# A change to a kernel

A Trainium2 kernel in Tile. Each change is traced through the code before it is run; then its result is given, and at the end why.

## The inputs

From the reference program:

~~~python
D_MODEL = 2048
BATCH = 1
SEQ = 256
DEPTH = 2
N_A_LAYERS = DEPTH // 2
N_B_LAYERS = DEPTH - N_A_LAYERS
MEM_LEN = 256
MEM_HEADS = 4
MEM_HEAD_DIM = 128
MEM_WIDTH = MEM_HEADS * MEM_HEAD_DIM
MIX_WIDTH = D_MODEL
POOL_WIDTH = MIX_WIDTH - MEM_WIDTH
POOL_WINDOWS = (2, 4, 8, 16)
N_POOL_GROUPS = len(POOL_WINDOWS)
POOL_GROUP = POOL_WIDTH // N_POOL_GROUPS
DIFF_HEAD_DIM = 64
DIFF_V_DIM = 2 * DIFF_HEAD_DIM
DIFF_HEADS = POOL_WIDTH // DIFF_V_DIM
DIFF_QK_WIDTH = DIFF_HEADS * DIFF_HEAD_DIM
DIFF_V_WIDTH = DIFF_HEADS * DIFF_V_DIM
KV_WIDTH = 2 * DIFF_QK_WIDTH + DIFF_V_WIDTH
ROPE_THETA = 500000.0
ROPE_DIM = DIFF_HEAD_DIM // 4
D_FF = 4 * D_MODEL
Q_BLOCK = 128
EPS = 1e-6
NEG_INF = -1e30
kernel_name = 'yoco_pool_diffattn_memory_hybrid'
_drawn_inputs = setup_inputs
def setup_inputs(seed: int = 0) -> dict:
    key = jax.random.key(seed)
    ks = jax.random.split(key, 20)
    f32 = jnp.float32
    def nrm(k, shape, scale):
        return jax.random.normal(k, shape, f32) * scale
    def gain(k, shape, noise=0.02):
        return 1.0 + noise * jax.random.normal(k, shape, f32)
    return {
        'x': nrm(ks[0], (BATCH, SEQ, D_MODEL), 1.0),
        'mem': nrm(ks[1], (BATCH, MEM_LEN, D_MODEL), 1.0),
        'mix_norm': gain(ks[2], (DEPTH, D_MODEL)),
        'w_in': nrm(ks[3], (DEPTH, D_MODEL, MIX_WIDTH), D_MODEL ** -0.5),
        'w_out': nrm(ks[4], (DEPTH, MIX_WIDTH, D_MODEL), 0.5 * MIX_WIDTH ** -0.5),
        'mem_norm': gain(ks[5], (DEPTH, D_MODEL)),
        'w_mem_kv': nrm(ks[6], (DEPTH, D_MODEL, 2 * MEM_WIDTH), D_MODEL ** -0.5),
        'mem_q_norm': gain(ks[7], (DEPTH, MEM_HEAD_DIM)),
        'mem_k_norm': gain(ks[8], (DEPTH, MEM_HEAD_DIM)),
        'ffn_norm': gain(ks[9], (DEPTH, D_MODEL)),
        'w_ff1': nrm(ks[10], (DEPTH, D_MODEL, D_FF), D_MODEL ** -0.5),
        'w_ff2': nrm(ks[11], (DEPTH, D_FF, D_MODEL), 0.5 * D_FF ** -0.5),
        'pool_w': nrm(ks[12], (N_A_LAYERS, N_POOL_GROUPS, POOL_GROUP, POOL_GROUP), POOL_GROUP ** -0.5),
        'pool_scale': gain(ks[13], (N_A_LAYERS, POOL_WIDTH), 0.1),
        'kv_norm': gain(ks[14], (D_MODEL,)),
        'w_kv': nrm(ks[15], (D_MODEL, KV_WIDTH), D_MODEL ** -0.5),
        'k_norm': gain(ks[16], (DIFF_HEAD_DIM,)),
        'q_norm': gain(ks[17], (N_B_LAYERS, DIFF_HEAD_DIM)),
        'diff_lambda': nrm(ks[18], (N_B_LAYERS, 4, DIFF_HEAD_DIM), 0.1),
        'subln_norm': gain(ks[19], (N_B_LAYERS, DIFF_V_DIM)),
    }
def setup_inputs(seed=0):
    import zlib
    import numpy as np
    out = dict(_drawn_inputs(seed))
    spreads = {}
    factors = {'mix_norm': 6.318,
     'mem_norm': 8.0,
     'mem_q_norm': 8.0,
     'mem_k_norm': 8.0,
     'ffn_norm': 3.539,
     'kv_norm': 8.0,
     'k_norm': 8.0,
     'q_norm': 8.0,
     'subln_norm': 8.0}
    for name, (base, spread) in spreads.items():
        noise = np.random.default_rng([zlib.crc32(name.encode()), seed]).standard_normal(out[name].shape)
        drawn = base * np.exp(spread * noise) if base else spread * noise
        out[name] = __import__('jax').numpy.asarray(drawn.astype(out[name].dtype))
    for name, factor in factors.items():
        out[name] = (out[name] * factor).astype(out[name].dtype)
    return out
~~~

## The kernel

This version passes the check below. Parts that the changes do not touch are left out, as marked.

~~~python
import math
from contextlib import ExitStack
import numpy as np
import concourse.bass as bass
import concourse.tile as tile
from concourse import mybir
from concourse._compat import with_exitstack
F32 = mybir.dt.float32
F32R = mybir.dt.float32r
BF16 = mybir.dt.bfloat16
AF = mybir.ActivationFunctionType
ALU = mybir.AluOpType
AX = mybir.AxisListType
PSUM = bass.MemoryType.PSUM
P = 128
T = 256
NK = 16
HEADS = 12
EPS = 1e-6
LAM_INIT = 0.8 - 0.6 * math.exp(-0.3)
NH = 725
NBLK = 5800
SLOTS, AHEAD, LOADS, KOFF, RAWS = 6, 3, 3, 2, 4
LAG = 4
CN = 0.5 ** (1.0 / 3.0)
LNC = math.log(CN)
G_MIX, G_MEM, G_FFN, G_KV = 0, 32, 64, 96
G_PS, G_MQ, G_MK, G_QN, G_KN, G_SUB = 112, 124, 126, 128, 129, 130
G_QR, G_KR = 131, 163
NPAR = 195
C_ID, C_MASK, C_COS, C_SIN, C_INV = 0, 128, 256, 288, 320
NCST = 336
NLAM = 256
WIN = (2, 4, 8, 16)
class Nothing:
    def _same(self, *a, **k):
        return self
    __call__ = __getattr__ = __getitem__ = __enter__ = _same
    __add__ = __radd__ = __sub__ = __rsub__ = __mul__ = __rmul__ = __floordiv__ = __neg__ = _same
    def __exit__(self, *a):
        return False
class Plan:
    def __init__(self):
        self.entries = []
        self.npos = 0
        self.jobs = []
        self.slabs = []
        self.whole = set()
    def close(self):
        prep = []
        for job in self.jobs:
            if job[0] == "N" and job[1] // 2 in self.whole:
                if job[1] % 2:
                    continue
                job = ("R", job[1] // 2)
            if job[0] == "S" and job[2] == 0:
                prep.insert(max(0, len(prep) - KOFF), ("K", job[1]))
            prep.append(job)
# ... lines 59 to 62 left out
        for p in prep:
            if p[0] == "K":
                self.loads += [("S", p[1], 0), ("S", p[1], 1)]
            elif p[0] == "N" and p[1] % 2 == 0:
                self.loads.append(("N", p[1] // 2))
            elif p[0] == "R":
                self.loads.append(("N", p[1]))
            self.need[p] = len(self.loads) - 1
        rows = sorted(self.loads, key=lambda r: r[0] == "N" and 8 * r[1] + 8 > self.npos)
        self.row = {r: h for h, r in enumerate(rows)}
        of = {}
        pos = 0
        for what in self.entries:
# ... lines 76 to 80 left out
class Feed:
    def __init__(self, tc, wst, wpool, rows, plan, dry):
        self.tc, self.nc, self.wst, self.wpool, self.rows = tc, tc.nc, wst, wpool, rows
# ... lines 84 to 87 left out
        self.raw = {}
# ... lines 89 to 92 left out
        if not dry:
            self.hi = wpool.tile([P, SLOTS * 512], F32R, name="hi_ring")
            self.lo = wpool.tile([P, SLOTS * 512], F32R, name="lo_ring")
            self.busy = [False] * (SLOTS + 2)
            self.at = 0
    def load(self, upto):
        while self.lp < min(upto, len(self.plan.loads)):
# ... lines 100 to 102 left out
            if r[0] == "N":
                n = min(1024, (self.plan.npos - 8 * r[1]) * P)
                t = self.wpool.tile([P, 1024], F32, tag="raw", bufs=RAWS, name=f"raw{h}")
            else:
                self.turn += 1
                c = self.turn % (3 + len(self.more))
                if c > 2:
                    pool, tag = self.more[c - 3]
                    self.lent[r] = tag
                    t = pool.tile([P, 1024], F32, tag=tag, name=f"slab{h}")
                else:
                    t = self.rows.tile([P, 1024], F32, tag="rows", bufs=3, name=f"slab{h}")
                other = self.plan.row[("S", r[1], 1)]
            step = 512 if self.lp == 0 else 1024
            for c in range(0, n, step):
                m = min(step, n - c)
                self.nc.sync.dma_start(t[:, c : c + m], self.wst[h, :, c : c + m])
            if r[0] == "S" and r[2] == 0:
                self.nc.gpsimd.dma_start(
                    t[:, 512:1024], self.wst[other, :, 512:1024], accum_op=ALU.add
# ... lines 123 to 136 left out
        self.at = a + n
        return a
    def _split(self, job, src, n):
# ... lines 140 to 147 left out
        cast = self.nc.scalar.copy(hi, src)
        if self.pp < 2 or job[0] == "S" and job[2] == 0:
            self.tc.keep_in_program_order(cast)
        self.nc.vector.tensor_sub(lo, src, hi.bitcast(F32))
# ... lines 152 to 157 left out
            if not self._split(p, self.raw[("N", p[1])], 2):
                return False
            del self.raw[("N", p[1])]
            return True
        if p[0] == "N":
            r = ("N", p[1] // 2)
            c = p[1] % 2 * 512
            if not self._split(p, self.raw[r][:, c : c + 512], 1):
                return False
            if c:
                del self.raw[r]
            return True
        ra, rb = self.raw[("S", p[1], 0)], self.raw[("S", p[1], 1)]
        t = ra[:, 0:512]
        if p[0] == "K":
            return True
        src, n = ((ra, 2), (t, 1), (rb, 2), (rb, 2))[p[2]]
        if not self._split(p, src, n):
            return False
        if p[2] == 0:
            sub(t, t, ra[:, 512:1024])
        if p[2] == 2:
            two = rb.rearrange("p (a c) -> p a c", a=2)
            add(two, t.unsqueeze(1).to_broadcast([P, 2, 512]), two)
        if p[2] == 3:
            for r in (("S", p[1], 0), ("S", p[1], 1)):
                del self.raw[r]
                self.lent.pop(r, None)
        return True
    def fill(self, job):
        i = self.plan.where[job]
        while self.pp < min(i + 1 + AHEAD, len(self.plan.prep)):
            if not self._prepare(self.plan.prep[self.pp]):
                assert self.pp > i
                break
            self.pp += 1
    def free(self, job):
        for i in self.split.pop(job)[2]:
            self.busy[i] = False
    def skip(self, what):
        if self.dry:
            self.plan.entries.append(what)
        self.pos += what[4]
    def quad(self, what):
        job = ("N", self.pos // 4)
        if self.dry:
            self.plan.entries.append(what)
            if self.pos % 4 == 0:
                self.plan.jobs.append(job)
                if self.rows_whole:
                    self.plan.whole.add(self.pos // 8)
            return Nothing(), Nothing()
        if self.pos // 8 in self.plan.whole:
            job = ("R", self.pos // 8)
            if self.pos % 8 == 0:
                self.fill(job)
            c = self.pos // 4 % 2 * 512
            return tuple(x[:, c : c + 512] for x in self.split[job][:2])
        if self.pos % 4 == 0:
            self.fill(job)
        return self.split[job][:2]
    def block(self, what):
        hi, lo = self.quad(what)
        s = slice(self.pos % 4 * P, self.pos % 4 * P + P)
        return hi[:, s], lo[:, s]
    def used(self, n=1):
        self.pos += n
        if self.dry:
            self.plan.npos = self.pos
        elif (self.pos - 1) // 8 in self.plan.whole:
            if self.pos % 8 == 0:
                self.free(("R", self.pos // 8 - 1))
        elif self.pos % 4 == 0:
            self.free(("N", self.pos // 4 - 1))
    def slab(self, rows):
        if self.dry:
            self.plan.slabs.append(rows)
        self.slab_no += 1
        return self.slab_no - 1
    def job(self, n, j):
        job = ("S", n, j)
        if self.dry:
            self.plan.jobs.append(job)
            return Nothing(), Nothing()
        self.fill(job)
        return self.split[job][:2]
    def job_used(self, n, j):
        if not self.dry:
            self.free(("S", n, j))
STEPS = (1, 2, 3, 4, 6, 7, 8, 10)
NB = 26
PHASES = (
    ("A", 0, 2), ("B", 0, 6), ("A", 2, 11), ("B", 6, 16), ("A", 11, 21), ("B", 16, 26), ("A", 21, 32)
)
LAST = len(PHASES) - 1
def ffn_plan(tiles):
    ready = {}
    for t, what in enumerate(tiles):
        if what[0] == "f" and what[1] % 2:
            ready[what[1] // 2] = t + LAG
    jobs = [(p, i, j) for p, (_, a, b) in enumerate(PHASES) for i in range(a, b) for j in range(4)]
    items = []
    turns = {}
    phase = since = 0
    for t, what in enumerate(tiles):
        room = 2 if phase == 0 or since < 2 else 4
        if room == 4 and since % 2 and what[0] == "f":
            room = 5
        since += 1
        first = len(items)
        while jobs and room and ready[jobs[0][1]] <= t and jobs[0][0] == phase:
            items.append(("s", *jobs.pop(0)))
            room -= 1
            if not jobs or jobs[0][0] != phase:
                items.append(("end", phase))
                if PHASES[phase][2] == NB:
                    turns = {60 + h: h for h in range(4)}
                phase += 1
                since = 0
                break
        if t in turns:
            assert len(items) - first > 2
            items.insert(first + 2, ("turn", turns[t]))
        items.append(what)
    assert not jobs
    return items
class Halves:
    def __init__(self, parts, n=NK // 2):
        self.parts = parts
        self.n = n
    def __getitem__(self, key):
        p, k, *rest = key
        n = self.n
        if isinstance(k, slice):
            h = k.start // n
            k = slice(k.start - n * h, k.stop - n * h)
        else:
            h, k = divmod(k, n)
        return self.parts[h][(p, k, *rest)]
@with_exitstack
def trunk(ctx: ExitStack, tc: tile.TileContext, *args):
    plan = Plan()
    none = Nothing()
    program(none, none, plan, True, *[none] * len(args))
    plan.close()
    program(ctx, tc, plan, False, *args)
    return plan.order
def program(ctx, tc, plan, dry, xT, memT, par, lam, cst, wst, yT):
    nc = tc.nc
    cp = ctx.enter_context(tc.tile_pool(name="cp", bufs=1))
    sp = ctx.enter_context(tc.tile_pool(name="sp", bufs=1))
    wp = ctx.enter_context(tc.tile_pool(name="wp", bufs=1))
    tp = ctx.enter_context(tc.tile_pool(name="tp", bufs=1))
    vp = ctx.enter_context(tc.tile_pool(name="vp", bufs=1))
    pp = ctx.enter_context(tc.tile_pool(name="pp", bufs=1, space=PSUM))
    dp = ctx.enter_context(tc.tile_pool(name="dp", bufs=1, space=bass.MemoryType.DRAM))
    nc.scalar.preload_act_table_set("natural_log_exp_and_others")
    feed = Feed(tc, wst, wp, tp, plan, dry)
    acc = {}
    pend = {}
    now = [0]
    def at(d, fn, rank=0):
        pend.setdefault(now[0] + d, []).append((rank, fn))
    def tick():
        now[0] += 1
        for _, fn in sorted(pend.pop(now[0], []), key=lambda r: r[0]):
            fn()
    def flush():
        while pend:
            tick()
    def vt(name):
        return vp.tile([P, T], F32, tag="v", bufs=6, name=name)
    def bk(tag, name, shape=(P, 512)):
        return pp.tile(list(shape), F32, tag=tag, bufs=1, name=name)
    turnm = [0]
    def mmt(name):
        turnm[0] += 1
        return bk(f"m{(turnm[0] - 1) % 3}", name)
    def stt(out, a, s, b, op0, op1, **kw):
        nc.vector.scalar_tensor_tensor(out=out, in0=a, scalar=s, in1=b, op0=op0, op1=op1, **kw)
    param = cp.tile([P, NPAR], F32, name="param")
    const = cp.tile([P, NCST - P], F32, name="const")
    def in_halves(name):
        return Halves(
            [sp.tile([P, NK // 2, 512], F32R, tag=f"S2{i}", name=f"{name}{i}") for i in "ab"]
        )
    memraw = sp.tile([P, NK, T], F32, tag="S1", name="memraw")
    def resid_part(i, name):
        return sp.tile([P, 4, T], F32, tag=f"resid{i}", name=name)
    resid = Halves([resid_part(i, f"resid{i}") for i in "abcd"], 4)
    gmem = cp.tile([P, NK], F32, name="gmem")
    nc.scalar.dma_start(gmem, par[:, G_MEM : G_MEM + NK])
    def load_mem(k, n):
        nc.sync.dma_start(memraw[:, k : k + n, :], memT[:, k : k + n, :])
    def load_x(k, n):
        nc.sync.dma_start(resid[:, k : k + n, :], xT[:, k : k + n, :])
    load_mem(0, 1)
    if not dry:
# ... lines 356 to 368 left out
    ones_d = cp.tile([P, P], F32, name="ones_d")
    ones_h = cp.tile([P, 2], F32, name="ones_h")
    eps = cp.tile([P, 1], F32, name="eps")
    lnc = cp.tile([P, 1], F32, name="lnc")
    nc.vector.memset(ones_d, 1.0 / 2048)
    ones_r = cp.tile([P, P], F32R, name="ones_r")
# ... lines 375 to 378 left out
    warm = pp.tile([P, P], F32, tag="st", bufs=1, name="warm")
    for _ in range(9):
        nc.tensor.matmul(warm, ones_d, ones_d, start=True, stop=True)
    def gcol(c):
        return param[:, c : c + 1]
    def rsqrt(out, mean):
        l = vt("rs_l")
        nc.scalar.activation(l, mean, AF.Ln, bias=eps)
        h = vt("rs_h")
        nc.scalar.activation(h, l, AF.Exp, bias=lnc, scale=-0.5)
        t = vt("rs_t")
        nc.scalar.activation(t, h, AF.Square)
        t2 = vt("rs_t2")
        stt(t2, mean, EPS, t, ALU.add, ALU.mult)
        stt(out, t2, 3.0 * CN * CN, h, ALU.subtract, ALU.mult, reverse0=True)
    def rough(lns, n):
        w = [cp.tile([P, 16], F32, tag="w8", bufs=8, name="rc")[:, :n] for _ in range(2)]
        for c, v, kw in lns:
            nc.scalar.activation(w[0][:, c], v, AF.Ln, **kw)
        nc.scalar.activation(w[1], w[0], AF.Exp, bias=lnc, scale=-0.5)
        return w[1]
    def rsqrt_cols(out, v, h=None):
        n = v.shape[-1]
        if h is None:
            h = rough([(slice(0, n), v, {})], n)
        w = [cp.tile([P, 16], F32, tag="w8", bufs=8, name="rc")[:, :n] for _ in range(2)]
        nc.vector.tensor_mul(w[0], h, h)
        nc.vector.tensor_mul(w[1], w[0], v)
        stt(out, w[1], 3.0 * CN * CN, h, ALU.subtract, ALU.mult, reverse0=True)
    def stat(name):
        return pp.tile([P, T], F32, tag="st", bufs=1, name=name)
    def split_gain(dst, src, g):
        nc.scalar.activation(dst[:, 0:T], src, AF.Copy, scale=g)
        stt(dst[:, T : 2 * T], src, g, dst[:, 0:T].bitcast(F32), ALU.mult, ALU.subtract)
    def split_plain(dst, src):
        nc.scalar.copy(dst[:, 0:T], src)
        nc.vector.tensor_sub(dst[:, T : 2 * T], src, dst[:, 0:T].bitcast(F32))
    def a_part(ps, w, l, n, ks, xs, first=True, last=True):
        ks = list(ks)
        i = 0
        while i < len(ks):
# ... lines 420 to 424 left out
            for j, k, hi, lo in two:
                nc.tensor.matmul(ps, hi, xs[:, k, :], start=first and j == 0, stop=False)
            for j, k, hi, lo in two:
                nc.tensor.matmul(
                    ps[:, T : 2 * T], lo, xs[:, k, 0:T], start=False,
                    stop=last and j == len(ks) - 1,
                )
            if feed.pos % 4 == 0:
                tick()
    def c_tile(ps, w, l, n, ks, xs):
        for i, k in enumerate(ks):
            hi, lo = feed.block((w, l, k, n, 1))
            nc.tensor.matmul(ps[:, 0:T], hi, xs[:, k, 0:T], start=i == 0, stop=False)
            nc.tensor.matmul(ps[:, 0:T], hi, xs[:, k, T : 2 * T], start=False, stop=False)
            nc.tensor.matmul(ps[:, 0:T], lo, xs[:, k, 0:T], start=False, stop=i == len(ks) - 1)
            feed.used()
            if feed.pos % 4 == 0:
                tick()
    def wide_step(ps, what, xs, k, i=None, w_first=False):
# ... lines 444 to 449 left out
        for t, j in steps:
            a, b = ((xh[t], hi), (xl[t], hi), (xh[t], lo))[j]
            if not w_first:
                a, b = ((xl[t], hi), (xh[t], hi), (xh[t], lo))[j]
            nc.tensor.matmul(ps[t], a, b, start=i == 0 and j == 0, stop=i == NK - 1 and j == 2)
        feed.used(4)
        tick()
    def b_tile(ps, w, l, c, xs):
# ... lines 458 to 465 left out
        for t in range(2):
            for k, (hi, lo) in zip(last, quads):
                xh, xl = (xs[:, k, o + t * P : o + t * P + P] for o in (0, T))
                for j, (a, b) in enumerate(((xl, hi), (xh, hi), (xh, lo))):
                    nc.tensor.matmul(ps[t], a, b, start=False, stop=k == NK - 1 and j == 2)
        for k in last:
            feed.used(4)
            tick()
    def rstd_from(name):
        st = stat("st_" + name)
        parts = tp.tile([P, 2, T], F32R, tag="rowsq", bufs=1, name="parts")
        split_plain(parts.rearrange("p a t -> p (a t)"), acc[name])
        for i in range(2):
            nc.tensor.matmul(st, ones_r, parts[:, i, :], start=i == 0, stop=i == 1)
        r = vp.tile([P, T], F32, tag="r_" + name, name="r_" + name)
        rsqrt(r, st)
        return r
    def columns(name):
# ... lines 484 to 489 left out
        v = cp.tile([P, 2], F32, tag="m2", bufs=12, name="cv")
        nc.vector.tensor_scalar_add(v, st[:, 0:4].rearrange("p (a b) -> p a b", b=2)[:, :, 0], EPS)
        col = cp.tile([P, 2], F32, tag="c_" + name, name="c_" + name)
        rsqrt_cols(col, v)
        col2 = cp.tile([P, 2], F32, tag="d_" + name, name="d_" + name)
        nc.vector.tensor_mul(col2, col, col)
        return col, col2
    def key_rows(ps, cols, d):
        n = 512 // d
        raw = tp.tile([P, 2, 512], F32, tag="rows", bufs=3, name="krow")
        v = vp.tile([P, 2, n], F32, tag="w16", bufs=6, name="kv")
        for t in range(2):
            nc.scalar.activation(raw[:, t, :], ps[t], AF.Copy, scale=cols[0][:, t : t + 1])
            sq = tp.tile([P, 512], F32, tag="rowsq", bufs=1, name="ksq")
# ... lines 504 to 509 left out
        y = vp.tile([P, 2 * n], F32, tag="w16", bufs=6, name="ky")
# ... lines 511 to 516 left out
    def query_rows(ps, cols, d):
        raw = tp.tile([P, 2, 512], F32, tag="rows", bufs=3, name="qrow")
        n = 512 // d
        v = vp.tile([P, 2 * n], F32, tag="w16", bufs=6, name="qv")
        for t in range(2):
            nc.scalar.copy(raw[:, t, :], ps[t])
            sq = tp.tile([P, 512], F32, tag="rowsq", bufs=1, name="qsq")
# ... lines 524 to 533 left out
    def query_scale(v, cols):
        n = v.shape[-1] // 2
        y = vp.tile([P, 2 * n], F32, tag="y16", bufs=3, name="qy")
        rsqrt_cols(y, v)
        for t in range(2):
            nc.vector.tensor_scalar_mul(
                y[:, n * t : n * t + n], y[:, n * t : n * t + n], cols[0][:, t : t + 1]
            )
        return y
    def rope(raw, tabs):
        rows = raw.rearrange("p t (h d) -> p t h d", d=64)
        c, s = (x.rearrange("p (t d) -> p t d", t=2).unsqueeze(2) for x in tabs)
        a = cp.tile([P, 2, 8, 16], F32, tag="rope_a", bufs=1, name="ra")
        b = vp.tile([P, 2, 8, 16], F32, tag="rope_b", bufs=1, name="rb")
# ... lines 548 to 555 left out
    def rope_tables(g, name):
        tabs = []
        for i, c in enumerate((C_COS, C_SIN)):
            t = cp.tile([P, 32], F32, name=f"{name}{i}")
            gb = param[:, g + 16 * i : g + 16 * i + 16].unsqueeze(1).to_broadcast([P, 2, 16])
            nc.vector.tensor_mul(
                t.rearrange("p (a b) -> p a b", a=2),
                const[:, c - P : c - P + 32].rearrange("p (a b) -> p a b", a=2), gb,
            )
            tabs.append(t)
        return tabs
    def turned(raw, i, tag):
        t4 = bk(tag, "tr", (P, 2, T))
        for c in range(2):
            for t in range(2):
                nc.tensor.transpose(
                    t4[:, c, t * P : t * P + P], raw[:, t, (i + c) * P : (i + c) * P + P], ident
                )
        return t4
    def turn_rows(raw, i, dst, g, tag=None):
        nc.scalar.activation(dst, turned(raw, i, tag or ("o" if i else "t")), AF.Copy, scale=g)
    def turn_split(raw, i, dst, g, tag=None):
        t4 = turned(raw, i, tag or ("o" if i else "t"))
        nc.scalar.activation(dst[0], t4, AF.Copy, scale=g)
        stt(dst[1], t4, g, dst[0].bitcast(F32), ALU.mult, ALU.subtract)
    def flat(x, k):
        return x[:, k : k + 2, :].rearrange("p a t -> p (a t)")
    held = {}
    def mem_query(src, gq, cols):
        q = [vp.tile([P, T], F32R, tag="v", bufs=6, name=f"mq{i}") for i in range(2)]
# ... lines 586 to 589 left out
        y = cp.tile([P, 2], F32, tag="m2", bufs=12, name="mq_y")
        def stats():
            held["sums"] = sums
        def sums(st):
            for t in range(2):
                nc.tensor.matmul(
                    st[:, 2 * t : 2 * t + 2], sq[:, t * P : t * P + P], ones_h,
                    start=True, stop=True,
                )
            return lambda: root(st)
        def root(st):
            v2 = cp.tile([P, 2], F32, tag="m2", bufs=12, name="mq_v")
            nc.vector.tensor_mul(v2, st.rearrange("p (a b) -> p a b", b=2)[:, :, 0], cols[1])
            nc.vector.tensor_scalar_add(v2, v2, EPS)
            def scale():
                rsqrt_cols(y, v2)
                nc.vector.tensor_mul(y, y, cols[0])
            at(2, scale)
# ... lines 608 to 610 left out
    def mem_head(q, y, k, v, e, pT, out, lag, tag, o_tag):
        def scores():
# ... lines 613 to 619 left out
            m = cp.tile([P, 2], F32, tag="m2", bufs=12, name="mm_max")
            nc.vector.tensor_reduce(out=m, in_=s, axis=AX.X, op=ALU.max, negate=True)
            nc.vector.tensor_mul(m, m, y)
            z = cp.tile([P, 2], F32, tag="m2", bufs=12, name="mm_sum")
# ... lines 624 to 628 left out
            def norm():
                zr = cp.tile([P, 2], F32, tag="m2", bufs=12, name="mm_rec")
                nc.vector.reciprocal(zr, z)
                for t in range(2):
                    if o_tag == "o":
                        nc.scalar.activation(
                            e[:, t, :], e[:, t, :], AF.Copy, scale=zr[:, t : t + 1]
                        )
                    else:
                        nc.vector.tensor_scalar_mul(e[:, t, :], e[:, t, :], zr[:, t : t + 1])
            at(2, norm)
        def turn():
            t4 = bk("t", "mt", (P, 2, T))
            for mb in range(2):
                for t in range(2):
                    nc.tensor.transpose(
                        t4[:, mb, t * P : t * P + P], e[:, t, mb * P : mb * P + P], ident
                    )
            nc.scalar.copy(pT[:, 0], t4)
            nc.vector.tensor_sub(pT[:, 1], t4, pT[:, 0].bitcast(F32))
        def pv():
            o = bk(o_tag, "mo", (P, T))
            for mb in range(2):
                for a, b in pairs:
                    nc.tensor.matmul(
                        o, v(mb)[a], pT[:, b, mb, :],
                        start=mb + a + b == 0, stop=mb == 1 and a == 1,
                    )
            nc.scalar.copy(out[:, 0:T], o)
            nc.vector.tensor_sub(out[:, T : 2 * T], o, out[:, 0:T].bitcast(F32))
# ... lines 659 to 661 left out
    def mem_gain(l):
        g = cp.tile([P, 1], F32, tag=f"mqg{l}", name=f"mqg{l}")
        nc.vector.tensor_scalar_mul(g, gcol(G_MQ + l), 128.0 ** -0.5)
        return g
    def add_square(key, src, first, act=False):
        if first:
            acc[key] = vp.tile([P, T], F32, tag="acc", bufs=1, name="acc")
            nc.gpsimd.tensor_mul(acc[key], src, src)
            return
        sq = vt("psq")
        if act:
            nc.scalar.activation(sq, src, AF.Square)
        else:
            nc.gpsimd.tensor_mul(sq, src, src)
        nc.gpsimd.tensor_add(acc[key], acc[key], sq)
    def later_square(n):
        if n == 0:
            acc["x"] = vp.tile([P, T], F32, tag="acc", bufs=1, name="acc")
            nc.scalar.activation(acc["x"], resid[:, 0, :], AF.Square)
            return
        sq = vt("later")
        nc.scalar.activation(sq, resid[:, n, :], AF.Square)
        nc.vector.tensor_add(acc["x"], acc["x"], sq)
    def resid_add(ps, n):
        nc.vector.tensor_add(resid[:, n, :], resid[:, n, :], ps[:, 0:T])
        nc.vector.tensor_add(resid[:, n, :], resid[:, n, :], ps[:, T : 2 * T])
    def resid_done(n, splits, square=True):
        for dst, g in splits:
            split_gain(dst[:, n, :], resid[:, n, :], gcol(g + n))
        if square:
            add_square("x", resid[:, n, :], n == 0)
    def ffn(l, xs, tag, done):
        if l:
            za = in_halves("za1")
        else:
            za = sp.tile([P, NK, 512], F32R, tag="S1", name="za0")
        zb = sp.tile([P, NK, 512], F32R, tag=tag, name=f"zb{l}")
        room = sp.tile([P, 4096], F32, tag="big", name=f"room{l}")
        feed.extra = None if dry else sp.tile([P, 2048], F32R, tag="half", name=f"slot{l}")
        feed.rows_whole = True
        pairs = [room[:, 1024 * j : 1024 * j + 1024] for j in range(3)]
        douts = [room[:, 3072 + 512 * j : 3584 + 512 * j] for j in range(2)]
        r2, r2c = [], []
        banks = []
        downs = [0]
        spots = [x[:, 2 * j : 2 * j + 2, :] for x in (za, zb) for j in range(8)]
        kept = dp.tile([P, NK, T], F32, tag="kept", name=f"kept{l}")
        for j in (2, 3, 0, 1):
            nc.sync.dma_start(kept[:, 4 * j : 4 * j + 4, :], resid.parts[j])
        def reload(tags):
            for i in tags:
                assert f"resid{i}" not in feed.lent.values()
                j = "abcd".index(i)
                resid.parts[j] = resid_part(i, f"resid{i}{l}")
                nc.sync.dma_start(resid.parts[j], kept[:, 4 * j : 4 * j + 4, :])
# ... lines 717 to 719 left out
        def take():
            return spare.pop(0)
        def left(i, what):
            due[i].remove(what)
            if what in "AB" and not {"A", "B"} & set(due[i]):
                spare.append(sat.pop(i))
            if not due[i]:
                spare.append(zat.pop(i))
        def zs(i):
            return spots[zat[i]]
        def z(j):
            return zs(j // 2)[:, j % 2, :]
        def sit(i):
            return spots[sat[i]].rearrange("p a c -> p (a c)")
        def both(i):
            return pairs[i % 3].rearrange("p (a c) -> p a c", a=2)
        def convert(i, late):
# ... lines 737 to 741 left out
            def add():
                nc.vector.tensor_add(u, u, v)
            def relu():
                nc.scalar.activation(u, u, AF.Relu)
            def square():
                nc.scalar.activation(u, u, AF.Square)
            def high():
                zat[i] = take()
                due[i] = ["A"] + (["B"] if i < NB else ["N"] * 8)
                nc.scalar.copy(zs(i)[:, :, 0:T], u)
            def low():
                zz = zs(i)
                nc.vector.tensor_sub(zz[:, :, T : 2 * T], u, zz[:, :, 0:T].bitcast(F32))
            def combine():
                nc.vector.tensor_sub(s3, a21, a11)
                nc.vector.tensor_sub(
                    part[:, 6:8, :], a22.unsqueeze(1).to_broadcast([P, 2, P]), part[:, 1:3, :]
                )
                nc.vector.tensor_sub(s4, a12, s2)
            def sums_high():
                sat[i] = take()
                nc.scalar.copy(sit(i)[:, 0:512].rearrange("p (a c) -> p a c", a=2), sums)
            def sums_low():
                h, l = (sit(i)[:, c : c + 512].rearrange("p (a c) -> p a c", a=2) for c in (0, 512))
                nc.vector.tensor_sub(l, sums, h.bitcast(F32))
# ... lines 767 to 783 left out
        def up_tile(j, ps):
            narrow(ps, "w_ff1", j, list(range(NK)), lambda k: xs[:, k, :])
            if j == 1:
                r2c.append(columns("x")[1])
                r2.append(rstd_from("x"))
                nc.scalar.activation(r2[0], r2[0], AF.Square)
            nc.scalar.copy(pairs[j // 2 % 3][:, 512 * (j % 2) : 512 * (j % 2) + 512], ps)
            if j % 2:
                convert(j // 2, (1, 1, 2, 2, 3, 4, 5, 6) if j == 63 else STEPS)
        def add_down(n, dout):
            d = dout[:, 0:T]
            nc.vector.tensor_add(d, d, dout[:, T : 2 * T])
            nc.vector.tensor_mul(d, d, r2[0])
            nc.vector.tensor_add(resid[:, n, :], resid[:, n, :], d)
        def down_tile(q, n, ps):
            ks = list(range(2 * NB, 4 * NK))
            if l == 1 and q == 3 and n == 7:
                narrow(ps, "w_ff2", n, ks[:-4], z)
                end = mmt("end")
# ... lines 803 to 811 left out
                tick()
                for i in range(NB, 32):
                    left(i, "N")
                rest = douts[(downs[0] + 1) % 2][:, 0:T]
# ... lines 816 to 819 left out
            narrow(ps, "w_ff2", n, ks, z)
            for i in range(NB, 32):
                left(i, "N")
            dout = douts[downs[0] % 2]
            downs[0] += 1
            nc.scalar.copy(dout, ps)
            def add():
                add_down(n, dout)
                if q == 3:
                    done(n)
            at(1, add)
        def bank():
            return pp.tile([P, 512], F32, tag="st", bufs=1, name="x_bank")
# ... lines 833 to 840 left out
            def plain(c, t):
                zk = zs(i)[:, c, :]
                return zk[:, t * P : t * P + P], zk[:, T + t * P : T + t * P + P]
            def summed(c):
                return sit(i)[:, c * P : c * P + P], sit(i)[:, 512 + c * P : 512 + c * P + P]
# ... lines 846 to 851 left out
            def run(j):
                hi, lo = feed.job(n, j)
                for c, (p, a) in enumerate(sides[j]):
                    s = slice(512 * c, 512 * c + 512)
                    (ah, al), ps = a(), banks[p]
                    nc.tensor.matmul(ps, al, hi[:, s], start=i == begin, stop=False)
                    nc.tensor.matmul(ps, ah, hi[:, s], start=False, stop=False)
                    nc.tensor.matmul(ps, ah, lo[:, s], start=False, stop=i == end - 1)
                feed.job_used(n, j)
                if j == 3:
                    left(i, half)
            return run
        def open_banks():
            ms = [f"m{(turnm[0] + i) % 3}" for i in range(3)]
            for p, tag in enumerate((*ms, "n0", "n1", "o", "t")):
                banks.append(bk(tag, f"p{p}"))
        part, turns, fetched = {}, [], []
        def finish_banks(p):
# ... lines 870 to 872 left out
            if p == LAST:
                upp, low = (
                    tp.tile([P, 2, 512], F32, tag="rows", bufs=3, name=f"c_{x}") for x in "ab"
                )
                x0, x2 = upp[:, 0, :], upp[:, 1, :]
            else:
                low = room[:, 3072:4096].rearrange("p (a c) -> p a c", a=2)
                x0 = tp.tile([P, 512], F32, tag="acc2", bufs=1, name="c_x")
                x2 = tp.tile([P, 512], F32, tag="rowsq", bufs=1, name="c_y")
            x3, x1 = low[:, 0, :], low[:, 1, :]
            corners = ((x0, x2), (x3, x1))
            add, sub = nc.vector.tensor_add, nc.vector.tensor_sub
            nc.scalar.copy(x0, p1)
            nc.scalar.copy(x1, p5)
            sub(x2, x0, p6)
            add(x3, x2, p7)
            add(x0, x0, p2)
            add(x2, x2, x1)
            add(x2, x2, p3)
            add(x1, x1, x3)
            add(x3, x3, p4)
            whole = end == (32 if half == "A" else NB)
            sides = ((x0, 0), (x2, 1), (low, slice(2, 4)))
            old = part.pop(half, None) if p < LAST else None
            def scale():
                for side, t in ((x0, 0), (x2, 0), (low, 1)):
                    grown = nc.scalar.activation(
                        side, side, AF.Copy, scale=r2c[0][:, t : t + 1]
                    )
                    if not dry:
                        tc.keep_in_program_order(grown)
            def gather():
                for side, c in sides:
                    nc.gpsimd.dma_start(side, old[:, c, :], accum_op=ALU.add)
            def park():
                for side, c in sides:
                    nc.sync.dma_start(part[half][:, c, :], side)
            def turn(h):
                c = 2 * h + 8 * (half == "A")
                t4 = bk(("t", "o", "n0", "n1")[h] if half == "A" else "st", "ct", (P, 2, T))
                for e in range(2):
                    n = (2 * h + e) // 4
                    w = (2 * h + e) % 4 * P
                    for t in range(2):
                        nc.tensor.transpose(
                            t4[:, e, t * P : t * P + P], corners[t][n][:, w : w + P], ident
                        )
                sums = nc.vector.tensor_add(resid[:, c : c + 2, :], resid[:, c : c + 2, :], t4)
                if not dry:
                    tc.keep_in_program_order(sums)
                if half == "A":
                    done(c)
                    done(c + 1)
            if p == LAST:
                for t, side in enumerate((upp, low)):
                    stt(
                        side, side, r2c[0][:, t : t + 1], fetched[t].bitcast(F32),
                        ALU.mult, ALU.add,
                    )
                for h in range(4):
                    at(7 + h, lambda h=h: turn(h))
                return
            if old is not None:
                at(10, gather)
            if not whole:
                part[half] = dp.tile([P, 4, 512], F32, tag=f"part{half}{begin}", name=f"part{l}{p}")
                at(6 if old is None else 17, park)
                if p == LAST - 2:
                    at(15, scale)
                return
            at(15, scale)
            turns.append(turn)
        tiles = [("f", j) for j in range(4 * NK)] + [("d", 3, n) for n in range(8)]
        items = ffn_plan(tiles)
        ups = items.index(("d", 3, 0))
        while items[ups - 1][0] != "f":
            ups -= 1
        runs = {}
        ends = [None]
        def go(some):
            for at_, what in some:
                if what[0] == "s":
                    p, i, j = what[1:]
                    if not banks:
                        open_banks()
                    if (p, i) not in runs:
                        runs[p, i] = slab_jobs(p, i)
                    runs[p, i](j)
                    if at_ < first_down and at_ >= ups:
                        tick()
                    if (p, i, j) == (LAST - 1, NB - 2, 3):
                        feed.more = feed.more[2:]
                    if (p, i, j) == (LAST, 23, 3):
                        reload("ab")
                    if (p, i, j) == (LAST, 28, 3):
                        feed.more = []
                        for t in range(2):
                            fetched.append(spots[take()])
                            nc.sync.dma_start(
                                fetched[t].bitcast(F32), part["A"][:, 2 * t : 2 * t + 2, :]
                            )
                    if (p, i, j) == (LAST, 31, 1):
                        reload("cd")
                    continue
                if what[0] == "turn":
                    turns[0](what[1])
                    continue
                if what[0] == "end":
                    finish_banks(what[1])
                    ends[0] = True
                    continue
                if at_ == len(items) - 3:
                    feed.extra = None
                ps = bank() if banks or ends[0] else mmt("ff")
                ends[0] = None
                if what[0] == "f":
                    up_tile(what[1], ps)
                else:
                    feed.rows_whole = False
                    down_tile(*what[1:], ps)
        first_down = items.index(("d", 3, 0))
        items = list(enumerate(items))
        go(items[:ups])
        def last():
            go(items[ups:])
            feed.rows_whole = False
        return last, first_down - ups + 4 * (32 - NB)
    big = sp.tile([P, 4096], F32, tag="big", name="big0")
    half = sp.tile([P, 2048], F32R, tag="half", name="half0")
    ups = [big[:, i * 816 : i * 816 + 816].rearrange("p (c t) -> p c t", c=3) for i in range(2)]
    sbs = [
        big[:, 1632 + i * 816 : 1632 + i * 816 + 816].rearrange("p (c t) -> p c t", c=3)
        for i in range(2)
    ]
    ebuf = big[:, 3264:3776].rearrange("p (a t) -> p a t", a=2)
    for u in ups:
        nc.vector.memset(u[:, :, 0:16], 0.0)
    mems = sp.tile([P, NK, 512], F32R, tag="S0", name="mems0")
    xs = in_halves("xs0")
    def mem_chunk(k):
        split_gain(mems[:, k, :], memraw[:, k, :], gmem[:, k : k + 1])
    def x_chunk(k):
        split_gain(xs[:, k, :], resid[:, k, :], gcol(G_MIX + k))
    def two_squares(key, src, k):
        two = src[:, k : k + 2, :].rearrange("p a t -> p (a t)")
        if k == 0:
            acc[key] = tp.tile([P, 2 * T], F32, tag="acc2", bufs=1, name="acc2")
            nc.scalar.activation(acc[key], two, AF.Square)
            return
        sq = tp.tile([P, 512], F32, tag="rowsq", bufs=1, name="sq2")
        nc.scalar.activation(sq, two, AF.Square)
        nc.vector.tensor_add(acc[key], acc[key], sq)
        if k == NK - 2:
            both, acc[key] = acc[key], vp.tile([P, T], F32, tag="acc", bufs=1, name="acc")
            nc.vector.tensor_add(acc[key], both[:, 0:T], both[:, T : 2 * T])
    mem_chunk(0)
    kps = [mmt("mk0") for _ in range(2)]
    vps = [bk(f"n{i}", "mv0") for i in range(2)]
    mem_c = []
    for k in range(NK):
        if 1 <= k < NK - 1:
            mem_chunk(k + 1)
        if k % 2 == 0 and k + 7 < NK:
            load_mem(k + 7, min(2, NK - k - 7))
        if k % 2 == 1:
            load_x(k - 1, 2)
        if k == 11:
            nc.sync.dma_start(const[:, 0:P], cst[:, 0:P])
            nc.sync.dma_start(const[:, P:], cst[:, 2 * P :])
        if k % 2 == 0 and k >= 2:
            two_squares("mem", memraw, k - 2)
        if k >= 6:
            x_chunk(k - 6)
        wide_step(kps, ("w_mem_kv", 0, k, 0, 4), mems, k, w_first=k < 2)
        wide_step(vps, ("w_mem_kv", 0, k, 1, 4), mems, k, w_first=k < 2)
        if k == 0:
            mem_chunk(1)
    two_squares("mem", memraw, NK - 2)
    mem_c.extend(columns("mem"))
    pooled = sp.tile([P, NK, 512], F32R, tag="S1", name="pooled")
    mrow = key_rows(kps, mem_c, P)
    mk = half.rearrange("p (b h t) -> p b h t", b=2, h=4)
    mk = [mk[:, b] for b in range(2)]
    for i in range(2):
        at(8, lambda i=i: turn_split(mrow, 2 * i, [x[:, 2 * i : 2 * i + 2, :] for x in mk], gcol(G_MK)))
    mv = [tp.tile([P, 2, 512], F32R, tag="rows", bufs=3, name="mv0"), pooled[:, 12:14, :]]
# ... lines 1059 to 1062 left out
    cat = sp.tile([P, NK, 512], F32R, tag="S0", name="cat0")
# ... lines 1064 to 1066 left out
    ld = cp.tile([P, 2], F32, tag="m2", bufs=12, name="ld")
# ... lines 1068 to 1071 left out
    le = cp.tile([P, 2], F32, tag="m2", bufs=12, name="le")
    nc.scalar.activation(le, ld, AF.Exp)
    nlam = cp.tile([P, 1], F32, name="nlam")
# ... lines 1075 to 1090 left out
    mq0 = [
        tp.tile([P, 4, T], F32R, tag="rows", bufs=3, name="mq0"),
# ... lines 1093 to 1127 left out
        def mean():
            stt(res, cur[:, :, 16:], 1.0 / w, up[:, :, 16:], ALU.mult, ALU.subtract)
            inv = const[:, C_INV - P : C_INV - P + w].unsqueeze(1).to_broadcast([P, 3, w])
            nc.vector.tensor_mul(res[:, :, 0:w], cur[:, :, 16 : 16 + w], inv)
            nc.vector.tensor_sub(res[:, :, 0:w], res[:, :, 0:w], up[:, :, 16 : 16 + w])
# ... lines 1133 to 1170 left out
    def last_group():
        group_w(0)
        flush()
# ... lines 1174 to 1179 left out
    def mem_again(p):
        mraw[p] = wp.tile([P, 4, T], F32, tag="raw", bufs=RAWS, name="memraw1")
        nc.sync.dma_start(mraw[p], memT[:, 4 * p : 4 * p + 4, :])
    def mem_ring(k):
        if k == 0:
            mraw["ring"] = sp.tile([P, 4, 512], F32R, tag="half", name="mring")
        split_gain(mraw["ring"][:, k % 4, :], mraw[k // 4][:, k % 4, :], gcol(G_MEM + 16 + k))
# ... lines 1187 to 1195 left out
    x_mx = sp.tile([P, NK, 512], F32R, tag="S0", name="x_mx")
# ... lines 1197 to 1200 left out
    kv = sp.tile([P, 4096], F32, tag="big", name="big1")
# ... lines 1202 to 1219 left out
    mv1 = tp.tile([P, 2, 512], F32, tag="rows", bufs=3, name="mv1")
    for t in range(2):
        nc.scalar.activation(mv1[:, t, :], vps[t], AF.Copy, scale=mem_c[0][:, t : t + 1])
    cat1 = sp.tile([P, NK, 512], F32R, tag="S1", name="cat1")
    halves = (slice(0, 64), slice(64, 128))
    def turn_keys(rows, i, chunk):
        t4 = turned(rows, i, "o" if i else "t")
        m, h = chunk // 6, 2 * (chunk % 6)
        for g, r in enumerate(halves):
            high, low = (
                cat1[x, h + g : h + g + 3 : 2, m * T : m * T + T] for x in (r, halves[1 - g])
            )
            nc.scalar.activation(high, t4[r], AF.Copy, scale=gcol(G_KN)[r])
            stt(low, t4[r], gcol(G_KN)[r], high.bitcast(F32), ALU.mult, ALU.subtract)
    ktab = rope_tables(G_KR, "krope")
    qtab = rope_tables(G_QR, "qrope")
    qcol = cp.tile([P, 1], F32, name="qcol")
    nc.vector.tensor_scalar_mul(qcol, gcol(G_QN), 0.125)
    def pair_of_banks(c, name):
        if c % 2:
            return [bk(f"n{i}", name) for i in range(2)]
        return [mmt(name) for _ in range(2)]
# ... lines 1242 to 1244 left out
        rows = key_rows(ps, c1, 64)
# ... lines 1246 to 1258 left out
    att = sp.tile([P, 4096], F32, tag="S2a", name="att")
    off = [0]
    def carve(n):
        off[0] += n
        return att[:, off[0] - n : off[0]]
# ... lines 1264 to 1267 left out
    mkv = sp.tile([P, 2, 2, 1024], F32R, tag="S2b", name="mkv")
    pT1 = []
    def split_mem(i, src):
        for c in (0, 512):
            hi, lo = (mkv[:, i, b, c : c + 512] for b in range(2))
            nc.scalar.copy(hi, src[:, c : c + 512])
            nc.vector.tensor_sub(lo, src[:, c : c + 512], hi.bitcast(F32))
        if i:
            pT1.append(tp.tile([P, 2, 2, T], F32R, tag="rows", bufs=3, name="pT1"))
# ... lines 1277 to 1281 left out
    qodd = sp.tile([P, 4, 512], F32R, tag="half", name="qodd")
# ... lines 1283 to 1290 left out
    def turn_queries(rows, i, block, spot):
# ... lines 1292 to 1308 left out
        both = wp.tile([P, 2, 512], F32R, tag="raw", bufs=RAWS, name="both")
# ... lines 1310 to 1316 left out
    gsub = cp.tile([P, 1], F32, name="gsub")
    nc.vector.tensor_scalar_mul(gsub, gcol(G_SUB), 1.0 - LAM_INIT)
    idb = cp.tile([P, P], BF16, name="idb")
    nc.vector.tensor_copy(idb, ident)
    mkb = cp.tile([P, P], BF16, name="mkb")
# ... lines 1322 to 1324 left out
    def diff_head(h, q, y, lag):
# ... lines 1326 to 1328 left out
        ez = vp.tile([P, 2], F32, tag="m4", bufs=6, name="ez")
        def scores():
# ... lines 1331 to 1344 left out
            mx = vp.tile([P, 4], F32, tag="m4", bufs=6, name="mx")
            z = vp.tile([P, 4], F32, tag="m4", bufs=6, name="z")
# ... lines 1347 to 1357 left out
            def norm():
                z0, z1 = (z.rearrange("p (t m) -> p t m", m=2)[:, :, m] for m in range(2))
                zr = cp.tile([P, 2], F32, tag="m2", bufs=12, name="zr")
                nc.vector.reciprocal(zr, z1)
                zl = cp.tile([P, 2], F32, tag="m2", bufs=12, name="zl")
                stt(zl, z0, nlam, zr, ALU.mult, ALU.mult)
                for t, e, dst in ((1, e1, a[:, P : P + T]), (0, e0, a[:, 0:P])):
                    stt(dst, e[:, 1, :], zl[:, t : t + 1], e[:, 0, :], ALU.mult, ALU.add)
                stt(ez, z0, EPS, z0, ALU.mult, ALU.mult)
            at(1, norm)
        def turn():
            dt = bk("t", "dt")
            sums = held.pop("sums", None)
            root = sums(dt[:, 384:388]) if sums else None
            for i in range(3):
                nc.tensor.transpose(dt[:, i * P : i * P + P], a[:, i * P : i * P + P], ident)
            nc.scalar.copy(aT, dt[:, 0:384])
            if root:
                root()
        osb = []
        def pv():
# ... lines 1379 to 1383 left out
            ss = cp.tile([P, 2], F32, tag="m2", bufs=12, name="o_ss")
# ... lines 1385 to 1393 left out
            def norm():
                v = cp.tile([P, 2], F32, tag="m2", bufs=12, name="o_v")
                stt(v, ss, 1.0 / P, ez, ALU.mult, ALU.add)
                yo = cp.tile([P, 2], F32, tag="m2", bufs=12, name="o_y")
                rsqrt_cols(yo, v, h2)
                x = vt("osb").rearrange("p (a b) -> p a b", a=2)
                for t in range(2):
                    nc.vector.tensor_scalar_mul(x[:, t, :], o[:, t, :], yo[:, t : t + 1])
                osb.append(x)
            at(1, norm)
        def back():
            f = bk("st", "o_t", (P, T))
            for t in range(2):
                nc.tensor.transpose(f[:, t * P : t * P + P], osb[0][:, t, :], ident)
            split_gain(cat1[:, h, :], f, gsub)
# ... lines 1409 to 1415 left out
        rows, v = query_rows(ps, c1, 64)
# ... lines 1417 to 1439 left out
    fx1 = sp.tile([P, NK, 512], F32R, tag="S0", name="fx1")
# ... lines 1441 to 1488 left out
    for c, rows, g in ((G_QN, G_QR, a["q_norm"][0]), (G_KN, G_KR, a["k_norm"])):
# ... lines 1490 to 1495 left out
def kernel(**inputs):
# ... lines 1497 to 1499 left out
    def chunks(v):
        return np.ascontiguousarray(v.reshape(T, NK, P).transpose(2, 1, 0))
# ... lines 1502 to 1509 left out
    args = [
        nc.dram_tensor(n, v.shape, mybir.dt.from_np(v.dtype), kind="ExternalInput").ap()
        for n, v in arrays.items()
    ]
    args.append(nc.dram_tensor("in_w", (NH, P, 1024), F32, kind="ExternalInput").ap())
    args.append(nc.dram_tensor("out_y", (P, NK, T), F32, kind="ExternalOutput").ap())
# ... lines 1516 to 1535 left out
~~~

## The check

Each version is built for the chip and then run in the instruction-level simulator with its race detector on. The run must end, and the outputs must be finite and agree with the reference within bounds. A version can fail by a data race, a semaphore race, a deadlock, NaN or inf, wrong values, a read of memory that it has not written, or a refusal by the build. The simulator fills memory that was never written with NaN and refuses most reads of bytes that still belong to an earlier tile. Tile gives a tile its slot at its first write; tiles of one tag take their slots in the order in which the code first writes them, while other ready work may be reordered; a deadlock over slots is found when the kernel is built.

## Change 1, to the kernel above

~~~diff
--- before.py
+++ after.py
@@ -245,9 +245,9 @@
         if not self.dry:
             self.free(("S", n, j))
 STEPS = (1, 2, 3, 4, 6, 7, 8, 10)
-NB = 26
+NB = 24
 PHASES = (
-    ("A", 0, 2), ("B", 0, 6), ("A", 2, 11), ("B", 6, 16), ("A", 11, 21), ("B", 16, 26), ("A", 21, 32)
+    ("A", 0, 2), ("B", 0, 5), ("A", 2, 10), ("B", 5, 16), ("A", 10, 20), ("B", 16, 24), ("A", 20, 32)
 )
 LAST = len(PHASES) - 1
 def ffn_plan(tiles):
@@ -261,8 +261,6 @@
     phase = since = 0
     for t, what in enumerate(tiles):
         room = 2 if phase == 0 or since < 2 else 4
-        if room == 4 and since % 2 and what[0] == "f":
-            room = 5
         since += 1
         first = len(items)
         while jobs and room and ready[jobs[0][1]] <= t and jobs[0][0] == phase:
@@ -962,7 +960,7 @@
                         tick()
                     if (p, i, j) == (LAST - 1, NB - 2, 3):
                         feed.more = feed.more[2:]
-                    if (p, i, j) == (LAST, 23, 3):
+                    if (p, i, j) == (LAST, 22, 3):
                         reload("ab")
                     if (p, i, j) == (LAST, 28, 3):
                         feed.more = []
~~~

### Trace

1. Hunks, in order.
   - `NB` goes from 26 to 24 and `PHASES` gets new bounds. This touches the z spots, the seven phase banks, slab rows and down blocks.
   - `ffn_plan` loses `room = 5`, so at most four slab jobs come before a tile.
   - `reload("ab")` moves from (LAST,23,3) to (LAST,22,3). This touches tags `resida` and `residb`.

2. Coverage. A ranges are 0–2, 2–10, 10–20, 20–32; B ranges are 0–5, 5–16, 16–24. They are contiguous. Both B end at 24 = NB and A end at 32 satisfy `whole = end == (32 if half == "A" else NB)`. `LAST` stays 6.

3. Does the weight array still fit `NH = 725`? Slabs per layer go from 58 to 56, and each has two rows: −4 rows. Down blocks go from 8·12 = 96 to 8·16 = 128: +32 blocks, +4 rows. The net is zero, and `npos` moves by 64 over two layers, a multiple of 8. The row count stays.

4. The plan by hand, with `ready[i] = 2i+5`.
   - Phase 0: t=5..8, two jobs each, end at 8.
   - Phase 1 (20 jobs): 2,2 at t=9,10, then 4 each, end at 14; slab 4 is ready at 13.
   - Phase 2 (32): t=15..23; slab 9 runs at 23, exactly its ready time.
   - Phase 3 (44): t=24..35; slab 15 runs at 35, ready 35.
   - Phase 4 (40): t=36..46.
   - Phase 5 (32): t=47..55, so `turns` for 60..63 are set in time.
   - Phase 6 (48): t=56..68; slab 31 runs at 68, ready 67.
   - Tiles run to t=71, so `assert not jobs` holds. Four jobs precede each of t=60..63, so `len(items) - first > 2` holds.

5. Do the 16 `spots` run out, now that eight z values wait for the down tiles? Taking the convert functions in printed order with `STEPS`, z is taken four ticks after tile 2i+1 and its sums eight ticks after, at four ticks a tile. At the end of t=24 slabs 0–4 are done: 7 z and 6 sums, 13. At t=36 slabs through 9 are done: z 10–17 and sums 10–16, 15. At t=56 z 20–27 and sums 20–26, 15. At t=65 there are 8 z, sums 29–31 and 2 `fetched`: 13. The peak is 15 of 16. The initial `spare` line is left out, but `spots` itself has 16 entries.

6. Does `reload("ab")` meet a lent tag? The cut `feed.more[2:]` is at (5,22,3), the last job at t=54. Slabs B23, A20, A21, A22 follow before the reload, four as before (B25, A21, A22, A23). Lookahead is `AHEAD = 3` preparations and a few loads, well short of four slabs; (n,3) pops `lent`. The reload falls at job 12 of phase 6, t=59, before the first turn at 60, whose `resid` add needs part a.

7. Is `resid` c/d ready? (LAST,28,3) is job 36, t=65; (LAST,31,1) is job 46, t=68. Down tiles add only to n=0..7, parts a and b. The A turns for c/d come 7–10 ticks after the end at t=68, with tiles d4–d7 offering about 16 ticks. They follow the reload.

8. Do the delayed bank steps collide? Gaps between ends are 6, 9, 12, 11, 9 and 13 tiles; the smallest, 24 ticks, follows phase 0, whose park is at 6. The others have at least 36 ticks against park at 17. Phase 5 ends at t=55: gather at 10, scale at 15, first turn about 20 ticks later. `low` shares `room[3072:4096]` with `douts`, and the B turns read it before d0 writes at t=64.

9. Down tiles: `ks = range(48, 64)`, 16 blocks. `due[i]` has eight "N", and eight tiles each call `left(i, "N")`. The z frees after A and the eighth N. The tick return `4 * (32 - NB)` = 32 equals 8·4.

10. Does four-job alignment strand the feed ring or slab slots? Late slabs fall whole before a tile, so the four down jobs sit between slab 29 and slab 30, and `K` for 30 lands among them after (29,3). That relaxes slot waits on `rows`. `_slots`, `_prepare` and `slab_jobs` are partly left out; what is printed gives no cycle.

11. The changed split follows through in every printed use of `NB`. The riskiest new access is the spot taken at t=36 and t=56, closed by the 15 of 16 count. A pass is forecast, with residual risk in the unseen spare list and feed slots.

Verdict before the run: it passes the check (chance of passing: 80 in 100).

### Result

The version passed the check. It also gave the right result on a Trainium2 chip.

## Why change 1 passed

A near version deadlocked:

~~~text
DeadlockException: Deadlock detected!
Tile slab99_2822 (needed by I-2823, InstDMACopy from kernel.py::119) is waiting for a slot of tag 'resida' of pool 'sp' (bufs=1); all of that tag's slots are held by resida_81.
Tile slab119_3324 (needed by I-3325, InstDMACopy from kernel.py::119) is waiting for a slot of tag 'residb' of pool 'sp' (bufs=1); all of that tag's slots are held by slab100_2873.
Tile slab120_3330 (needed by I-3331, InstDMACopy from kernel.py::119) is waiting for a slot of tag 'residc' of pool 'sp' (bufs=1); all of that tag's slots are held by slab105_2974.
[cut]
~~~

From that version to this one:

~~~diff
--- before.py
+++ after.py
@@ -961,5 +961,5 @@
                     if (p, i, j) == (LAST - 1, NB - 2, 3):
                         feed.more = feed.more[2:]
-                    if (p, i, j) == (LAST, 23, 3):
+                    if (p, i, j) == (LAST, 22, 3):
                         reload("ab")
                     if (p, i, j) == (LAST, 28, 3):
~~~

The place most easily broken is the order of `reload("ab")` and the first `turn`. `turn(0)` adds into `resid[:, c : c + 2, :]` with c = 0, which is whatever tile `resid.parts[0]` names at that moment. Tag `resida` has one slot, and slabs have borrowed it since the copy to `kept`.

Phase 6 now starts at slab 20 and runs 2, 2, 4, 4 jobs at t=56 to 59, so (LAST,22,3) is its twelfth job, at t=59. (LAST,23,3) is the sixteenth, at t=60, and `items.insert(first + 2, ("turn", turns[t]))` puts `turn(0)` after the fourteenth. `if (p, i, j) == (LAST, 22, 3):` therefore rebinds part a first.

The near version rebinds too late. `turn(0)` is then a late access to the original tile, so that tile cannot be released, while slab99 needs its slot: "held by resida_81". The message does not name the add; it is likely the last accessor. Only part a is affected, since the reload precedes `turn(1)`; `residb` and `residc` are held by slabs, likely knock-on waits.

In the original kernel phase 6 began at slab 21, so (LAST,23,3) was itself the twelfth job, also at t=59. The deciding rule comes from the code and the message: a lent tag's old tile must have no access after the loan that depends on the borrowing slab or on work behind it.

The trace in hindsight. Step 6 decided it: job 12 at t=59, ahead of the turn at 60, with four slabs between the cut of `feed.more` and the reload. It did not spell out that a late reload makes the add use the old tile, and step 11 ranked the z spots as riskier than this order. The recounts agree: phase ends 8, 14, 23, 35, 46, 55, 68; spot counts 13, 15, 15, 13; zero net rows. The result settles the doubts about the spare list and the feed slots for this schedule. Step 5 relied partly on left-out `convert` lines, and step 10's claim that slot waits relax was a guess over `_slots`, `_prepare` and `slab_jobs`.

To carry over. When phase bounds move in a kernel that lends a tile's slot and later rebinds the tile, recount at which job the rebind falls and check that it precedes the first access through the rebound name.
